# A change to a kernel

A Trainium2 kernel in raw Bass. Each change is traced through the code before it is run; then its result is given, and at the end why.

## The inputs

From the reference program:

~~~python
D_MODEL = 1024
BATCH = 1
SEQ = 256
DEPTH = 2
GRID_W = 64
CTX_LEN = 256
EPS = 1e-6
N_HEADS = 8
HEAD_DIM = 64
V_DIM = 2 * HEAD_DIM
QK_W = N_HEADS * 2 * HEAD_DIM
ATTN_W = N_HEADS * V_DIM
ROPE_HALF = HEAD_DIM // 2
ROPE_BASE = 10000.0
Q_BLOCK = 128
POOL_SIZES = (2, 4, 8, 16)
N_POOL_GROUPS = 4
POOL_W = D_MODEL
POOL_G = POOL_W // N_POOL_GROUPS
CONV_W = D_MODEL
CONV_K = 3
N_BRANCH = 3
N_MOD = 6
N_KEYS = 128
N_EXPERTS = N_KEYS * N_KEYS
PEER_HEADS = 8
PEER_TOPK = 16
PEER_QDIM = 256
PEER_HALF = PEER_QDIM // 2
PEER_CHUNK = 128
Q_OFF = 0
K_OFF = Q_OFF + QK_W
V_OFF = K_OFF + QK_W
POOL_OFF = V_OFF + ATTN_W
CIN_OFF = POOL_OFF + POOL_W
CB_OFF = CIN_OFF + CONV_W
CC_OFF = CB_OFF + CONV_W
GATE_OFF = CC_OFF + CONV_W
IN_W = GATE_OFF + N_BRANCH * D_MODEL
PLE_DIM = 256
MIX_WIDTH = D_MODEL
RET_HEAD_DIM = 128
RET_HEADS = (MIX_WIDTH // 2) // RET_HEAD_DIM
RET_WIDTH = RET_HEADS * RET_HEAD_DIM
MOBA_HEAD_DIM = 128
MOBA_WIDTH = MOBA_HEADS * MOBA_HEAD_DIM
def setup_inputs(seed=0):
    out = dict(first_inputs(seed))
    for name, value in second_inputs(seed + 1).items():
        if name != "x":
            out[name + "_2"] = value
    return out
def setup_inputs(seed=0):
    import zlib
    import numpy as np
    out = dict(_drawn_inputs(seed))
    spreads = {}
    factors = {'q_norm_g': 5.734,
     'k_norm_g': 5.631,
     'lam_vecs': 2.861,
     'attn_norm_g': 4.069,
     'pool_scale': 3.441,
     'norm_g_2': 2.954,
     'ret_norm_g_2': 6.261,
     'q_norm_g_2': 8.0,
     'k_norm_g_2': 8.0,
     'ple_norm_g_2': 15.82}
    for name, (base, spread) in spreads.items():
        noise = np.random.default_rng([zlib.crc32(name.encode()), seed]).standard_normal(out[name].shape)
        drawn = base * np.exp(spread * noise) if base else spread * noise
        out[name] = __import__('jax').numpy.asarray(drawn.astype(out[name].dtype))
    for name, factor in factors.items():
        out[name] = (out[name] * factor).astype(out[name].dtype)
    return out
~~~

## The kernel

This version passes the check below. Parts that the changes do not touch are left out, as marked.

~~~python
import math
from contextlib import ExitStack
import numpy as np
import concourse.bass as bass
from concourse import mybir
F32 = mybir.dt.float32
U32 = mybir.dt.uint32
ALU = mybir.AluOpType
ACT = mybir.ActivationFunctionType
AX_X = mybir.AxisListType.X
P = 128
BANK = 512
D = 1024
KC = D // P
SEQ = 256
# ... lines 16 to 21 left out
N_EXPERTS, N_KEYS = 16384, 128
PEER_HEADS, TOPK = 8, 16
STEPS = 2 * PEER_HEADS
# ... lines 25 to 29 left out
N_BUCKETS, MAX_DISTANCE = 32, 2048
# ... lines 31 to 39 left out
class Signal:
    def __init__(self, sem, counts, step):
        self.sem, self.counts, self.step, self.n = sem, counts, step, 0
    def inc(self, ins, *key):
        self.n += self.step
        ins.then_inc(self.sem, self.step)
        if key:
            self.counts.put(key, self.n)
        return self.n
class Lane:
    def __init__(self, name, e, ops, passed=None):
        self.name, self.e, self.ops = name, e, ops
        self.passed = {} if passed is None else passed
# ... lines 53 to 55 left out
    def inc(self, ins, *key):
        self.last = self.ops.inc(ins, *key)
    def until(self, signal, value):
        if self.passed.get(signal, 0) < value:
            self.e.wait_ge(signal.sem, value)
            self.passed[signal] = value
    def wait_ge(self, of, *key):
        signal = of.ops if isinstance(of, Lane) else of
        self.until(signal, signal.counts.at(key))
# ... lines 65 to 69 left out
    def mark(self, *key):
        self.ops.counts.put(key, max(self.ops.n, 1))
def alone(program):
    for _ in program:
        pass
def together(main, sides):
    def items():
        for first, last, program in sides:
# ... lines 78 to 81 left out
    for slot in main:
# ... lines 83 to 86 left out
class Kernel:
    def __init__(self, nc, ctx, counts, dram):
        self.nc, self.d, self.counts = nc, dram, counts
        def signal(name, step):
            return Signal(ctx.enter_context(nc.semaphore(name)), counts, step)
# ... lines 92 to 95 left out
        self.sp = Lane("sp", nc.sync, signal("sp_ops", 1))
        self.engines = (self.pe, self.act, self.dve, self.pool)
        self.w_in = [signal(f"weights_landed{s}", 16) for s in range(3)]
# ... lines 99 to 106 left out
        self.keys_in = signal("keys_landed", 16)
        self.ahead_in = signal("ahead_landed", 16)
        self.tables_in = signal("tables_landed", 16)
        self.p_in = signal("p_landed", 16)
        self.stored = signal("stored", 16)
        self.mods_out = [signal(f"mods_stored{g}", 16) for g in range(3)]
# ... lines 113 to 129 stand in the diff
        self.ident = sb("ident", P)
        self.rope = sb("rope", 2, 4, 32)
        self.small = sb("small", 640)
        self.tmp2 = sb("tmp2", 4, BANK)
        self.mrow = sb("mrow", BANK)
        self.smallu = sb("smallu", 96, dt=U32)
# ... lines 136 to 142 stand in the diff
    def ba(self, tile):
        return self.big[:, tile, 3 * D:4 * D]
# ... lines 145 to 149 left out
    def load_w(self, sp, s, parts, release, *key):
        if self.w_release[s]:
            sp.wait_ge(self.pe, *self.w_release[s])
        for dst, src in parts[:-1]:
            self.w_in[s].inc(sp.e.dma_start(dst, src))
        self.w_in[s].inc(sp.e.dma_start(*parts[-1]), "w", *key)
        self.w_release[s] = release
    def wk(self, s, kc=KC):
        return self.w[s][:, 0:kc * BANK].rearrange("p (k n) -> p k n", k=kc)
# ... lines 159 to 161 left out
    def linear_load(self, sp, name, c, source, kc=KC, last=0):
        self.load_w(sp, c % 2, [(self.wk(c % 2, kc), source(c))], (name, "mm", c, last), name, c)
    def linear_sp(self, sp, name, chunks, source, kc=KC, last=0):
        for c in range(chunks):
            self.linear_load(sp, name, c, source, kc, last)
    def linear_pe(self, pe, name, lhs, tiles, chunks, out, kc=KC, rows=P, flip=0, guard=None, beside=None):
        nb = len(tiles)
        for c in range(chunks):
            s = c % 2
            pe.wait_ge(self.w_in[s], "w", name, c)
# ... lines 172 to 182 left out
    def transposed_pe(self, pe, name, src, n_tiles, banks=8, ready=None):
        for tile in range(n_tiles):
            if ready:
                ready(tile)
            for half in range(2):
                i = 2 * tile + half
                if i >= banks:
                    pe.wait_ge(self.act, name, "turned", i - banks)
                for j in range(4):
                    ins = pe.e.transpose(self.ps[:, i % banks, j * P:(j + 1) * P], src(tile)[:, (4 * half + j) * P:(4 * half + j + 1) * P],
                                         self.ident[:, :])
                pe.inc(ins, name, "turn", i)
    def transposed_act(self, act, name, n_tiles, dst, banks=8):
        for i in range(2 * n_tiles):
            act.wait_ge(self.pe, name, "turn", i)
            tile, k0 = i // 2, 4 * (i % 2)
# ... lines 199 to 214 left out
    def norm_dve(self, dve, name, tiles, dst, slots, modulated):
        n = len(tiles)
        gain = None
        if slots is not None:
            gain, shift = self.bc[:, slots[0], :], self.bc[:, slots[2], :]
            dve.wait_ge(self.row_in[slots[0]], "row", name, 0)
        if modulated:
            dve.wait_ge(self.row_in[slots[1]], "row", name, 1)
            dve.wait_ge(self.row_in[slots[2]], "row", name, 2)
# ... lines 224 to 237 left out
    def expert_gain_dve(self, dve, name):
        gain = self.bc[:, 3, :]
        for i in range(3):
            dve.wait_ge(self.row_in[3 + i], "row", name, i)
        dve.inc(dve.x.scalar_tensor_tensor(out=gain, in0=self.bc[:, 4, :], scalar=1.0, in1=gain, op0=ALU.add, op1=ALU.mult))
# ... lines 243 to 257 left out
        dve.inc(dve.x.scalar_tensor_tensor(out=out, in0=self.h[:, tile, :], scalar=s, in1=self.bc[:, 3, :], op0=ALU.mult, op1=ALU.mult))
        dve.inc(dve.x.tensor_tensor(out, out, self.bc[:, 5, :], ALU.add), name, "normed", tile)
        if tile:
            dve.mark(name, "normed")
    def start_sp(self, sp):
# ... lines 263 to 266 left out
        for dst, src in [(self.rope[:, :, :, :], d["rope"]), (self.small[:, 312:316], d["mask"]),
                         (self.h[:, 0:2, :], d["x"].rearrange("b (t p) d -> p (b t) d", p=P))]:
            self.start_in.inc(sp.e.dma_start(dst, src))
        self.start_in.inc(sp.e.dma_start(self.h[:, 2:4, :], d["ctx"].rearrange("b (t p) d -> p (b t) d", p=P)), "start")
# ... lines 271 to 283 stand in the diff
        self.c_in.inc(sp.e.dma_start(self.small[:, 32:48].rearrange("p (k s) -> p k s", s=2), self.d["c_cols"]), "c")
        self.bmod_in.inc(sp.e.dma_start(self.ident[:, :], self.d["ident"]))
# ... lines 286 to 290 left out
    def mods_stored(self, sp, l, rows):
        for r in rows:
            for c in (2 * r, 2 * r + 1):
                sp.wait_ge(self.mods_out[(12 * l + c) % 3], "mods", 12 * l + c)
    def mod_pe(self, pe, n):
        cT, slot, bank = self.small[:, 32:48], self.mod_slot[n], 6 + n % 2
        w = self.wk(slot)
        pe.wait_ge(self.w_in[slot], "w", "mod", n)
# ... lines 299 to 310 left out
    def mod_turn_pe(self, pe, n):
        picked = self.ident[0:98, :].rearrange("p (g s) -> p g s", g=4)[:, :, 0:2]
        pe.wait_ge(self.act, "mod copied", n)
        ins = pe.e.matmul(self.ps[:, 6 + n % 2, P:P + 8], self.mrow[0:98, self.mod_place(n)], picked, start=True, stop=True)
        pe.inc(ins, "mod turned", n)
    def mod_out_act(self, act, n):
        l, c, at = n // 12, n % 12, self.mod_place(n)
        act.wait_ge(self.pe, "mod", n)
        if n >= 3:
            if (n - 3) % 12 < 4:
                act.wait_ge(self.pe, "mod turned", n - 3)
# ... lines 322 to 331 left out
    def mod_column_act(self, act, n):
        first = 32 * (n // 12) + 8 * (n % 12)
        act.wait_ge(self.pe, "mod turned", n)
# ... lines 335 to 340 left out
        dve.inc(dve.x.scalar_tensor_tensor(out=scale, in0=scale, scalar=1.0, in1=gain, op0=ALU.add, op1=ALU.mult), "mod gain", l)
# ... lines 342 to 431 left out
    def columns(self, name, l, c):
        return self.d[name][l, c].rearrange("p (k n) -> p k n", n=BANK)
# ... lines 434 to 437 left out
    def project_act(self, act, name, tiles, first, chunks, flip=0, beside=None):
# ... lines 439 to 498 left out
    def gated_sp(self, sp, l, branch, product, beside=None):
# ... lines 500 to 517 left out
    def gated_pe(self, pe, l, branch, tiles, product, beside=None):
# ... lines 519 to 553 left out
    def gated_act(self, act, l, branch, tiles, product, beside=None):
# ... lines 555 to 565 left out
    def gated_dve(self, dve, l, branch, tiles, product, first, scale_row=None, beside=None):
# ... lines 567 to 632 left out
        return dict(e=a[:, 0:1024].rearrange("p (i n) -> p i n", i=2), a=a[:, 1024:1536], aT=a[:, 1536:2048],
                    m=self.small[:, 96 + 8 * s:104 + 8 * s])
# ... lines 635 to 641 left out
        nu, total = len(units), len(units) * N_HEADS // 2
# ... lines 643 to 651 left out
        def scores(n):
            s, q = units[n % nu]
            pe.wait_ge(self.act, *key, "turned", n // nu, s, 1)
            if n >= 4:
                pe.wait_ge(self.act, *key, "o", n - 4)
            qkT = self.att_lane(s)
            for i in range(2):
                half = slice(64 * i, 64 * i + 64)
                ins = pe.e.matmul(self.ps[:, self.att_bank(n) + i, :], qkT[half, 0, q * P:(q + 1) * P], qkT[half, 1, :], start=True, stop=True)
            pe.inc(ins, *key, "scores", n)
# ... lines 662 to 691 left out
        nu, total = len(units), len(units) * N_HEADS // 2
# ... lines 693 to 732 left out
        bank = lambda n: 2 * ((n + 2) % 4)
# ... lines 734 to 744 left out
        key, total = ("att", l), len(units) * N_HEADS // 2
# ... lines 746 to 788 left out
    def residual_dve(self, dve, name, tiles, gate_rows, beside=None):
# ... lines 790 to 802 left out
    def mod_row(self, l, s, base=0):
        return lambda i: self.d["mods"][l, s:s + 1, (base + i) * D:(base + i + 1) * D]
# ... lines 805 to 873 left out
        pe.wait_ge(self.act, f"mT{l}", "turned", 2 * len(tiles) - 1)
# ... lines 875 to 1069 left out
        for turn in range(KC):
# ... lines 1071 to 1077 left out
        xT, place = self.aheadT(), self.ahead_place()
        proj_w, conv_w = self.ahead_w()
        for turn in range(KC):
# ... lines 1081 to 1102 left out
        for turn in range(KC):
# ... lines 1104 to 1126 left out
        for turn in range(KC):
# ... lines 1128 to 1139 left out
            dve.inc(dve.x.tensor_tensor(self.tmp2[:, 2, SEQ:2 * SEQ], y, place[1], ALU.mult), "ahead", "convolved", turn)
    def side_plan(self, name, stages, first, last):
        total = sum(time for _, time, _ in stages)
        plan, at, n = {"emptied": []}, first, 0
        for stage, time, by in stages:
# ... lines 1145 to 1149 left out
    def slot(self, name, stage, share, lag=0):
        at, length, _ = self.plans[name][stage]
# ... lines 1152 to 1155 left out
        use = self.plans[name][stage][2] + n
# ... lines 1157 to 1163 left out
    def side_linear_sp(self, sp, name, stage, chunks, source, slots=(0, 1)):
# ... lines 1165 to 1167 left out
    def side_linear_pe(self, pe, name, stage, chunks, lhs, slots=(0, 1), first=0, n_all=None):
# ... lines 1169 to 1198 left out
    def side_gated_pe(self, pe, name, stage, product, lhs, turned, ready=None):
# ... lines 1200 to 1248 left out
    def side_gated_dve(self, dve, name, stage, product, sg, merged, src, first, scale_row=None):
# ... lines 1250 to 1327 left out
        flat = self.big[:, :, :].rearrange("p a n -> p (a n)")
        early = flat[:, 12288:14336]
        tmp = self.tmp[:, :, :].rearrange("p a b -> p (a b)")
        w1 = self.w[1]
        turned = lambda a: a.rearrange("p (k t) -> p k t", k=KC)
        units = [w1[:, 1024 + 1024 * u:2048 + 1024 * u] for u in range(2)]
        return dict(early=turned(early), q=lambda i: early[:, i * D:(i + 1) * D], k=lambda i: self.big[:, 2 + i, 2 * D:3 * D],
                    v=lambda i: self.big[:, 2 + i, 3 * D:4 * D], xT=turned(self.tmp2[:, :, :].rearrange("p a b -> p (a b)")),
                    merged=[self.merged[:, 2 + i, :] for i in range(2)], sg=[tmp[:, i * BANK:(i + 1) * BANK] for i in range(2)],
                    gate=tmp[:, 1024:1280], y=tmp[:, 1280:1536], z=tmp[:, 1536:1536 + SEQ + 2],
                    convT=lambda k: self.big[:, 2 + k // 4, 2 * D + k % 4 * SEQ:2 * D + (k % 4 + 1) * SEQ], pooled_in=lambda i: self.big[:, 2 + i, 3 * D:4 * D],
                    band=early.rearrange("p (a w t) -> p a w t", a=2, w=4), row=self.bc[:, 5, :], taps=self.small[:, 288:312].rearrange("p (k t) -> p k t", t=3),
# ... lines 1340 to 1469 left out
        cols = lambda head: slice(head * P, (head + 1) * P)
# ... lines 1471 to 1478 left out
        def scores(u):
            head, i = u // 2, u % 2
            bank = self.side_take(pe, name, "att", 3 * head + 1 + i)
            pe.wait_ge(self.act, name, "qk turned", head)
            qkT = v["qkT"][head % 2]
            for a in range(2):
                half = slice(64 * a, 64 * a + 64)
                if a:
                    pe.wait_ge(pe, name, "half", u)
                ins = pe.e.matmul(self.ps[:, bank, a * SEQ:(a + 1) * SEQ], qkT[half, i * P:(i + 1) * P], qkT[half, SEQ:2 * SEQ], start=True, stop=True)
                pe.inc(ins, name, "scores" if a else "half", u)
# ... lines 1490 to 1516 left out
        bank = lambda u: self.side_bank(name, "att", 3 * (u // 2) + 1 + u % 2)
# ... lines 1518 to 1574 left out
        flat = self.xT[:, :, :].rearrange("p k n -> p (k n)")
# ... lines 1576 to 1602 left out
    def pairs(self, part):
        return slice(part % 4 * PART, part % 4 * PART + PART)
    def peer_sp(self, sp, l, stream, row):
        name = f"peer{l}{stream}"
        keys = self.peer_views()["keys"]
        for c in range(4):
            self.load_w(sp, c % 2, [(self.wk(c % 2), self.columns("peer_wq", l, c))], (name, "q", 4 * c + 3), name, c)
            if c == 1:
                sp.wait_ge(self.dve, f"norm2{l}{stream}", "normed")
                self.keys_in.inc(sp.e.dma_start(keys, self.d["keysT"][l]), name, "keys")
                self.load_row(sp, 0, row(5), name, "gate")
# ... lines 1614 to 1618 left out
        ready = (lambda tile: None) if stream else lambda tile: pe.wait_ge(self.dve, f"norm2{l}0", "normed", tile)
        self.transposed_pe(pe, f"{name} xT", lambda t: self.merged[:, t, :], 2, ready=ready)
        pe.wait_ge(self.act, f"{name} xT", "turned", 3)
        def query(i):
            c, g = i // 4, i % 4
            if not g:
                pe.wait_ge(self.w_in[c % 2], "w", name, c)
            if i >= 3:
                pe.wait_ge(self.act, name, "q out", i - 3)
            for k in range(KC):
                ins = pe.e.matmul(self.ps[:, 5 + i % 3, 0:256], self.wk(c % 2)[:, k, g * P:(g + 1) * P], p["xT"][:, k, :],
                                  start=k == 0, stop=k == KC - 1)
            pe.inc(ins, name, "q", i)
        def scores(step):
            tile, head = step // PEER_HEADS, step % PEER_HEADS
            pe.wait_ge(self.act, name, "q out", 2 * head + 1)
            pe.wait_ge(self.keys_in, name, "keys")
            if step:
                pe.wait_ge(self.dve, name, "ranked", step - 1)
            if step >= 2:
                pe.wait_ge(self.dve, name, "diag" if step % 2 else "eidxT", step // 2 - 1)
            for i in range(2):
                g = 2 * head + i
                ins = pe.e.matmul(p["score"][:, i * P:(i + 1) * P], p["qT"][:, tile, g, :], p["keys"][:, g * P:(g + 1) * P], start=True, stop=True)
            pe.inc(ins, name, "scores", step)
# ... lines 1644 to 1661 left out
        for at, (kind, e) in enumerate(self.peer_order()):
# ... lines 1663 to 1688 left out
    def peer_act(self, act, l, stream):
        name, p = f"peer{l}{stream}", self.peer_views()
        self.transposed_act(act, f"{name} xT", 2, p["xT"])
        for i in range(16):
            act.wait_ge(self.pe, name, "q", i)
            act.inc(act.e.copy(p["qT"][:, :, i, :], self.ps[:, 5 + i % 3, 0:256].rearrange("p (t n) -> p t n", t=2)), name, "q out", i)
            if i == 3:
                self.gate_exp_act(act, name, p, 0)
        for at, (kind, e) in enumerate(self.peer_order()):
            yield at
            if kind == "u":
                if e % TOPK == 11 and e // TOPK + 1 < STEPS:
                    self.gate_exp_act(act, name, p, e // TOPK + 1)
                if e % PART == PART - 1:
                    act.wait_ge(self.dve, name, "inner", e // PART)
                    if e >= PART:
                        act.wait_ge(self.pe, name, "weights turned", e // PART - 1)
                    act.inc(act.e.activation(p["g2"], p["g1"], ACT.Tanh), name, "tanh", e // PART)
# ... lines 1707 to 1710 left out
    def top16_dve(self, dve, s, scratch, best, idx):
        dve.inc(dve.x.max(best[:, 0:8], s))
        dve.inc(dve.x.max_index(idx[:, 0:8], best[:, 0:8], s))
        dve.inc(dve.e.match_replace(scratch, best[:, 0:8], s, -3.0e38))
        yield
        dve.inc(dve.x.max(best[:, 8:16], scratch))
        dve.inc(dve.x.max_index(idx[:, 8:16], best[:, 8:16], scratch))
    def route_dve(self, dve, l, name, p, step):
        tile, cols = step // PEER_HEADS, slice(step % PEER_HEADS * TOPK, step % PEER_HEADS * TOPK + TOPK)
# ... lines 1720 to 1781 left out
    def peer_dve(self, dve, l, stream, ahead=False):
        name, p = f"peer{l}{stream}", self.peer_views()
        dve.wait_ge(self.pe, f"{name} xT", "turn", 3)
# ... lines 1785 to 1789 left out
        routing = iter(())
        for at, (kind, e) in enumerate(self.peer_order()):
# ... lines 1792 to 1796 left out
            tile, part, step, k = e // P, e // PART, e // TOPK, e % TOPK
# ... lines 1798 to 1800 left out
            if k == 0:
                if step % 2:
                    dve.wait_ge(self.pe, name, "experts turned", part)
                    if part >= 2:
                        dve.wait_ge(self.pe, name, "sum", 16 * (part - 2) + 15)
                    dve.inc(dve.x.tensor_copy(p["eidxT"][part % 2], p["turnedE"]), name, "eidxT", part)
                alone(routing)
                routing = self.route_dve(dve, l, name, p, step + 1) if step + 1 < STEPS else iter(())
# ... lines 1809 to 1812 left out
            row = p["ring"][:, slot, :]
# ... lines 1814 to 1822 left out
    def peer_pool(self, pool, l, stream):
        name, p = f"peer{l}{stream}", self.peer_views()
        order, ring = self.peer_order(), self.ring_of(l, stream)
        for at, (kind, e) in enumerate(order):
            yield at
            tile, part, slot = e // P, e // PART, at % ring
            if at >= ring:
                before, b = order[at - ring]
                if before == "u":
                    pool.wait_ge(self.dve, name, "dot", b)
                else:
                    pool.wait_ge(self.pe, name, "sum", b // 2)
            if kind == "u":
                if e % TOPK == 0:
                    pool.wait_ge(self.dve, name, "experts", e // TOPK)
                table, index = self.d["u"], p["eidx"][tile][:, e % P:e % P + 1]
            else:
                if e % PART == 0:
                    pool.wait_ge(self.dve, name, "eidxT", part)
                i = 8 * (e % 4) + e % PART // 4
# ... lines 1843 to 1848 stand in the diff
        self.tables_in.inc(sp.e.dma_start(hot, self.d["bucket_hot"]))
        self.tables_in.inc(sp.e.dma_start(rel, self.d["rel_bias_2"]), "buckets")
# ... lines 1851 to 1853 left out
        turned = self.merged[:, 2:4, :]
        for qt in range(2):
            src = bass.AP(self.d["line"].tensor, SEQ - (qt + 1) * P, [[1, P], [BANK, 4], [1, SEQ]])
# ... lines 1857 to 1885 left out
    def second_setup_pool(self, pool):
        b4 = self.bias.rearrange("p (h q k) -> p h q k", h=4, q=2)
        for qt in range(2):
            pool.wait_ge(self.act, "bias", qt, 1)
            pool.inc(pool.e.affine_select(out=b4[:, :, qt, :], in_=b4[:, :, qt, :], compare_op=ALU.is_ge, fill=NEG_INF, base=qt * P,
                                          pattern=[[0, 4], [-1, SEQ]], channel_multiplier=1), "masked", qt)
    def in2_cols(self, c):
        part, turn, s = c // 4, (c % 4) // 2, c % 2
        first = turn * 2048 + part * 1024 + s * BANK
# ... lines 1895 to 1898 left out
    def second_sp(self, sp, i):
# ... lines 1900 to 1905 left out
        else:
            sp.wait_ge(self.dve, "qk ready", 0)
# ... lines 1908 to 2097 left out
    def heads2_act(self, act, i):
        for pair in range(RET_HEADS // 2):
# ... lines 2100 to 2114 left out
            for s in range(2):
                B = 4 * s
# ... lines 2117 to 2128 left out
    def heads2_dve(self, dve, i):
        for pair in range(RET_HEADS // 2):
            key = ("heads", i, pair)
            for s in range(2):
                B, cols = 4 * s, slice(pair * 1024 + s * 512, pair * 1024 + (s + 1) * 512)
                sT, sm = self.w[s][:, 2048:2560], self.w[s][:, 2560:3072]
                mx = self.small[:, 400 + 8 * s:408 + 8 * s]
                dve.wait_ge(self.pe, *key, "scores", s)
# ... lines 2137 to 2173 left out
    def ret_scaled_dve(self, dve, i, pair):
        dve.wait_ge(self.pool, "ret norm", i, pair, "rstd")
        for t in range(2):
            for s in range(2):
                first, n = pair * 256 + s * P, 384 + 4 * pair + 2 * t + s
# ... lines 2179 to 2186 left out
    def program_sp(self):
# ... lines 2188 to 2192 left out
        self.ahead_prep_sp(sp)
        self.peer_sp(sp, 0, 1, self.mod_row(0, 1))
# ... lines 2195 to 2201 stand in the diff
        self.stored.inc(sp.e.dma_start(self.d["out"].rearrange("b (t p) d -> p (b t) d", p=P), self.h[:, 0:2, :]), "out")
        sp.wait_ge(self.stored, "out")
    def program_pe(self):
# ... lines 2205 to 2208 left out
        self.ahead_prep_pe(pe)
        self.after(pe, "ahead ready")
# ... lines 2211 to 2217 stand in the diff
        self.second_pe(pe, 0)
        self.second_pe(pe, 1)
    def program_act(self):
# ... lines 2221 to 2229 left out
        together(self.peer_act(act, 0, 1), [(0, 512, self.ahead_act(act.beside()))])
        self.end(act, "peer01")
# ... lines 2232 to 2238 stand in the diff
        self.second_act(act, 1)
    def program_dve(self):
# ... lines 2241 to 2249 left out
        self.after(dve, "ahead ready")
        self.norm_dve(dve, "norm201", [2, 3], xn, (3, 4, 5), True)
        together(self.peer_dve(dve, 0, 1, True), [(0, 512, self.ahead_dve(dve.beside()))])
# ... lines 2253 to 2259 stand in the diff
    def program_pool(self):
# ... lines 2261 to 2267 left out
        self.norm_pool(pool, "norm201", 2)
# ... lines 2269 to 2275 stand in the diff
        self.second_pool(pool, 1)
# ... lines 2277 to 2288 left out
def tables():
# ... lines 2290 to 2294 left out
    pos = np.arange(SEQ)
# ... lines 2296 to 2315 left out
    half = N_BUCKETS // 2
# ... lines 2317 to 2323 left out
def host_arrays(inputs):
    a = {n: np.ascontiguousarray(inputs[n]) for n in DIRECT}
    for n in BY_COLUMNS:
        w = np.asarray(inputs[n])
        L, k, cols = w.shape
# ... lines 2329 to 2336 left out
    a["c_cols"] = np.ascontiguousarray(c.reshape(2, KC, P).transpose(2, 1, 0))
    a["norm1_cols"] = np.ascontiguousarray(np.asarray(a["norm1_g"]).reshape(2 * KC, P).T)
    a["conv_w"] = np.ascontiguousarray(np.asarray(inputs["conv_w"]).reshape(L, 3, KC, P).transpose(0, 3, 2, 1))
# ... lines 2340 to 2345 stand in the diff
    return a
def program(nc, arrays, known):
    dram = {n: nc.dram_tensor(f"in_{n}", a.shape, mybir.dt.from_np(a.dtype), kind="ExternalInput").ap() for n, a in arrays.items()}
    dram["mods"] = nc.dram_tensor("mods", (2, 2, 6 * D), F32).ap()
    dram["ahead"] = nc.dram_tensor("ahead", (NT, P, 4 * D), F32).ap()
    dram["ahead_conv"] = nc.dram_tensor("ahead_conv", (KC, P, SEQ), F32).ap()
    dram["line"] = nc.dram_tensor("line", (4, BANK), F32).ap()
    dram["out"] = nc.dram_tensor("out_0", (1, SEQ, D), F32, kind="ExternalOutput").ap()
# ... lines 2354 to 2367 left out
~~~

## The check

Each version is built for the chip and then run in the instruction-level simulator with its race detector on. The run must end, and the outputs must be finite and agree with the reference within bounds. A version can fail by a data race, a semaphore race, a deadlock, NaN or inf, wrong values, a read of memory that it has not written, or a refusal by the build. The simulator fills memory that was never written with NaN and refuses most reads of bytes that still belong to an earlier tile.

## Change 1, to the kernel above

~~~diff
--- before.py
+++ after.py
@@ -113,17 +113,20 @@
         self.proj_out = signal("proj_stored", 16)
         self.conv_out_sem = signal("conv_stored", 16)
         self.gathered = [signal(f"gathered{s}", 16) for s in range(RING)]
+        self.streamed = [signal(f"streamed{s}", 16) for s in range(9)]
+        self.gate_in = signal("expert_gate_landed", 16)
         self.w_release, self.mod_slot = [None, None, None], {}
         self.plans, self.beside_call = {}, {}
         self.slots = {ring: {row: at % ring for at, row in enumerate(self.peer_order())} for ring in (RING, RING_BESIDE)}
         def sb(name, *shape, dt=F32):
             return ctx.enter_context(nc.sbuf_tensor(name, [P, *shape], dt))
         self.h = sb("h", 4, D)
-        self.xT = sb("xT", KC, BANK)
+        self.arena = sb("arena", 24 * D)
+        self.xT = self.arena[:, 0:4 * D].rearrange("p (k n) -> p k n", k=KC)
+        self.bb = self.arena[:, 4 * D:8 * D]
+        self.big = self.arena[:, 8 * D:24 * D].rearrange("p (a n) -> p a n", a=4)
         self.w = [sb(f"w{s}", KC * BANK) for s in range(2)]
-        self.big = sb("big", 4, 4 * D)
         self.merged = sb("merged", 4, D)
-        self.bb = sb("bb", 16 * 256)
         self.bc = sb("bc", 6, D)
         self.w.append(self.bc[:, 0:4, :].rearrange("p a b -> p (a b)"))
         self.tmp = sb("tmp", 4, BANK)
@@ -136,7 +139,8 @@
         self.ps = ctx.enter_context(nc.psum_tensor("ps", [P, 8, BANK], F32))
         self.minus_half = self.small[:, 0:1]
         self.root_2_pi = self.small[:, 1:2]
-        self.iota = self.small[:, 48:64]
+        self.keys_iota = sb("keys_iota", N_KEYS)
+        self.iota = self.keys_iota[:, 0:TOPK]
         self.mcol = self.small[:, 320:384]
     def side_lanes(self):
         return [e.beside() for e in (self.pe, self.act, self.dve, self.pool, self.sp)]
@@ -271,13 +275,14 @@
         self.mod_load(sp, 2, 2)
         self.mod_load(sp, 3, 1)
     def start_pool(self, pool):
-        pool.inc(pool.e.iota(self.smallu[:, 64:80], pattern=[[1, TOPK]], base=0, channel_multiplier=0), "iota")
+        numbers = self.arena[:, 0:N_KEYS].bitcast(U32)
+        pool.inc(pool.e.iota(numbers, pattern=[[1, N_KEYS]], base=0, channel_multiplier=0), "iota")
     def start_dve(self, dve):
         dve.inc(dve.e.memset(self.minus_half, -0.5))
         dve.inc(dve.e.memset(self.root_2_pi, ROOT))
         dve.inc(dve.e.memset(self.ps[:, 6:8, 0:P], 0.0))
         dve.wait_ge(self.pool, "iota")
-        dve.inc(dve.e.tensor_copy(self.iota, self.smallu[:, 64:80]))
+        dve.inc(dve.e.tensor_copy(self.keys_iota[:, :], self.arena[:, 0:N_KEYS].bitcast(U32)))
     def mod_place(self, n):
         return slice((1 + n % 3) * P, (2 + n % 3) * P)
     def mods_start_sp(self, sp):
@@ -1843,6 +1848,351 @@
                 table, index = self.d["v"], p["eidxT"][part % 2][:, i:i + 1]
             ins = pool.e.indirect_dma_start(p["ring"][:, slot, :], None, table, bass.IndirectOffsetOnAxis(index, 0))
             self.gathered[slot].inc(ins, name, kind, e)
+    def dense_views(self, l, stream):
+        flat = self.arena
+        pairs = lambda first: [flat[:, first + P * t:first + P * (t + 1)] for t in range(2)]
+        low, late = self.dense_first(l, stream)
+        held = self.bc[:, 3, 0:768].rearrange("p (i t) -> p i t", i=3)
+        hot = lambda first: flat[:, first:first + BANK].rearrange("p (i k j) -> p i k j", i=2, k=TOPK)
+        slots = [self.bc[:, 0, :], self.bc[:, 1, :], self.bc[:, 2, :], flat[:, 3 * D:4 * D], flat[:, 0:D], flat[:, D:2 * D], self.bc[:, 4, :]]
+        if (l, stream) == (0, 1):
+            slots += [self.tmp[:, 2 * a:2 * a + 2, :].rearrange("p a b -> p (a b)") for a in range(2)]
+        if (l, stream) == (1, 0):
+            slots += [self.h[:, 2 + a, :] for a in range(2)]
+        return dict(picked=flat[:, 0:512].rearrange("p (t i k) -> p t i k", t=2, i=2), top=pairs(512), gates=pairs(768), cand=flat[:, 1024:1280],
+                    cand2=flat[:, 1280:1536], hot=hot(1536), hot2=hot(2048), s2=flat[:, 2560:2816], best=flat[:, 2816:2848],
+                    idxf=flat[:, 2848:2880], ab=flat[:, 2880:2912], pos2=flat[:, 2912:2944].bitcast(U32), sums=flat[:, 2944:2960],
+                    idx=self.smallu[:, 0:32], pos=self.smallu[:, 32:48], low=low, late=late, held=held, slots=slots,
+                    keys=self.bc[:, 3:5, :].rearrange("p a b -> p (a b)"), qT=self.bb.rearrange("p (t g n) -> p t g n", t=2, g=16),
+                    xT=self.merged[:, 0:2, :].rearrange("p a b -> p (a b)").rearrange("p (k t) -> p k t", k=KC),
+                    score=[self.ps[:, 2 + a, 0:256] for a in range(2)],
+                    hots=[self.bc[:, 1 + a, 0:768] for a in range(2)])
+    def dense_first(self, l, stream):
+        return (8, True) if (l, stream) == (0, 0) else (32, False)
+    def dense_unit(self, l, stream, i1):
+        low, late = self.dense_first(l, stream)
+        if i1 >= 64:
+            return 8 + i1 - 64
+        return low + i1
+    def dense_slab(self, unit, n=1):
+        return self.arena[:, 256 * unit:256 * (unit + n)]
+    def dense_items(self, l, stream):
+        low, late = self.dense_first(l, stream)
+        early = list(range(24, 64)) if late else list(range(64))
+        items, at = [], 0
+        for step in range(STEPS):
+            items.append(("scores", step, 0.3))
+            until = len(early) * (step + 1) // STEPS
+            for r in range(4):
+                items.append(("route", step, 2.0))
+                upto = at + (until - at + 3 - r) // (4 - r)
+                items += [("u", i, 0.05) for i in early[at:upto]]
+                at = upto
+        items += [("turn", 0, 0.5), ("turn", 1, 1.5)]
+        u = lambda i: ("u", i, 1.73)
+        v = lambda i: ("v", i, 1.73)
+        def groups(chunk, beside, time):
+            out, done = [], 0
+            for n in range(64):
+                out.append(("group", (chunk, n), time))
+                upto = len(beside) * (n + 1) // 64
+                out += beside[done:upto]
+                done = upto
+            return out
+        if late:
+            items += [u(i) for i in range(24)]
+            items += groups(0, [], 1.3)
+            for i in range(64):
+                items += [v(i), u(64 + i)]
+            items += groups(1, [], 1.3)
+        else:
+            items += groups(0, [u(i) for i in range(64, 88)], 0.65)
+            for i in range(40):
+                items += [v(i), u(88 + i)]
+            items += groups(1, [v(i) for i in range(40, 64)], 0.65)
+        items += [v(i) for i in range(64, 128)]
+        total = sum(time for _, _, time in items)
+        out, now = [], 0
+        for kind, n, time in items:
+            out.append((512 * now / total, kind, n))
+            now += time
+        return out
+    def dense_stream(self, l, stream):
+        items, p = self.dense_items(l, stream), self.dense_views(l, stream)
+        first = [k for at, k, n in items if k in ("turn", "u", "v")].index("turn")
+        after = [0, 6, 4, 5] + list(range(7, len(p["slots"])))
+        out, held, k = [], {}, 0
+        for at, kind, n in items:
+            if kind in ("u", "v"):
+                slot = k % 4 if k < first else after[(k - first) % len(after)]
+                out.append((kind, n, slot, held.get(slot)))
+                held[slot] = (kind, n, at)
+                k += 1
+        return out
+    def dense_slots(self, l, stream):
+        return {(kind, n): slot for kind, n, slot, _ in self.dense_stream(l, stream)}
+    def dense_sp(self, sp, l, stream):
+        name = f"peer{l}{stream}"
+        for c in range(4):
+            self.load_w(sp, c % 2, [(self.wk(c % 2), self.columns("peer_wq", l, c))], (name, "q", 4 * c + 3), name, c)
+            if c == 1:
+                sp.wait_ge(self.dve, f"norm2{l}{stream}", "normed")
+                self.keys_in.inc(sp.e.dma_start(self.dense_views(l, stream)["keys"], self.d["keysT"][l]), name, "keys")
+    def dense_pool(self, pool, l, stream):
+        name, p = f"peer{l}{stream}", self.dense_views(l, stream)
+        pool.wait_ge(self.dve, f"norm2{l}{stream}", "normed")
+        turned = False
+        for kind, n, slot, before in self.dense_stream(l, stream):
+            if before is not None:
+                yield before[2]
+                pool.wait_ge(self.pe, name, before[0], before[1])
+            elif slot in (4, 5, 6):
+                pool.wait_ge(self.pe, name, "indices turned", 1)
+            src = self.d["uT"][l * N_KEYS + n, :, :] if kind == "u" else self.d["v"][l * N_EXPERTS + n * N_KEYS:l * N_EXPERTS + (n + 1) * N_KEYS, :]
+            self.streamed[slot].inc(pool.e.dma_start(p["slots"][slot], src), name, "landed", kind, n)
+        self.mods_stored(pool, l, [5])
+        pool.wait_ge(self.dve, name, "hots", 1, 63)
+        row = self.mod_row(l, stream)(5)
+        self.gate_in.inc(pool.e.dma_start(self.bc[:, 3, :], row.broadcast_to((P, D))), name, "gate")
+    def dense_hid(self, n, early):
+        return self.ps[:, n % 2, 0:256] if early else self.ps[:, 4, 0:256]
+    def dense_group(self, chunk, n):
+        return self.ps[:, 4, 0:256] if chunk else self.ps[:, 2 + n % 2, 0:256]
+    def dense_pe(self, pe, l, stream):
+        name, p = f"peer{l}{stream}", self.dense_views(l, stream)
+        slots, items = self.dense_slots(l, stream), self.dense_items(l, stream)
+        if stream:
+            pe.wait_ge(self.dve, f"norm2{l}{stream}", "normed")
+        ready = (lambda tile: None) if stream else lambda tile: pe.wait_ge(self.dve, f"norm2{l}0", "normed", tile)
+        self.transposed_pe(pe, f"{name} xT", lambda t: self.merged[:, t, :], 2, ready=ready)
+        pe.wait_ge(self.act, f"{name} xT", "turned", 3)
+        def query(i):
+            c, g = i // 4, i % 4
+            if not g:
+                pe.wait_ge(self.w_in[c % 2], "w", name, c)
+            if i >= 3:
+                pe.wait_ge(self.act, name, "q out", i - 3)
+            for k in range(KC):
+                ins = pe.e.matmul(self.ps[:, 5 + i % 3, 0:256], self.wk(c % 2)[:, k, g * P:(g + 1) * P], p["xT"][:, k, :],
+                                  start=k == 0, stop=k == KC - 1)
+            pe.inc(ins, name, "q", i)
+        def scores(step):
+            tile, head = step // PEER_HEADS, step % PEER_HEADS
+            pe.wait_ge(self.act, name, "q out", 2 * head + 1)
+            pe.wait_ge(self.keys_in, name, "keys")
+            if step >= 2:
+                pe.wait_ge(self.dve, name, "ranked", step - 2)
+            for i in range(2):
+                g = 2 * head + i
+                ins = pe.e.matmul(p["score"][step % 2][:, i * P:(i + 1) * P], p["qT"][:, tile, g, :], p["keys"][:, g * P:(g + 1) * P],
+                                  start=True, stop=True)
+            pe.inc(ins, name, "scores", step)
+        for i in range(2):
+            query(i)
+        scores(0)
+        for i in range(2, 6):
+            query(i)
+        scores(1)
+        for i in range(6, 16):
+            query(i)
+        users, early, n_early, passed = [], True, 0, []
+        first_v = next(n for _, kind, n in items if kind == "v")
+        last_v = [n for _, kind, n in items if kind == "v"][-1]
+        for at, kind, n in items:
+            yield at
+            if kind == "scores" and 1 <= n < STEPS - 1:
+                scores(n + 1)
+            elif kind == "u":
+                pe.wait_ge(self.streamed[slots["u", n]], name, "landed", "u", n)
+                back = 2 if early else 1
+                if len(users) >= back:
+                    pe.wait_ge(self.act, name, "hid", users[-back])
+                w = p["slots"][slots["u", n]].rearrange("p (k n) -> p k n", k=KC)
+                hid = self.dense_hid(len(users), early)
+                for k in range(KC):
+                    ins = pe.e.matmul(hid, w[:, k, :], p["xT"][:, k, :], start=k == 0, stop=k == KC - 1)
+                pe.inc(ins, name, "u", n)
+                users.append(n)
+            elif kind == "turn":
+                pe.wait_ge(self.dve, name, "gates", n)
+                for i in range(3):
+                    src = p["gates"][n] if i == 2 else p["picked"][:, n, i, :]
+                    ins = pe.e.transpose(self.ps[:, 2 + n, i * P:(i + 1) * P], src, self.ident[:, :])
+                pe.inc(ins, name, "indices turned", n)
+            elif kind == "group":
+                chunk, g = n
+                pe.wait_ge(self.dve, name, "hots", chunk, g)
+                if chunk:
+                    if g:
+                        pe.wait_ge(self.dve, name, "weights", 1, g - 1)
+                    else:
+                        pe.wait_ge(self.act, name, "hid", users[-1])
+                elif g >= 2:
+                    pe.wait_ge(self.dve, name, "weights", 0, g - 2)
+                else:
+                    pe.wait_ge(self.act, name, "indices", 1)
+                out, hots = self.dense_group(chunk, g), p["hots"][g % 2]
+                for j in range(4):
+                    ins = pe.e.matmul(out[:, 64 * j:64 * j + 64], hots[:, P * j:P * j + P], hots[:, BANK + 64 * j:BANK + 64 * j + 64], start=True, stop=True)
+                pe.inc(ins, name, "group", chunk, g)
+            elif kind == "v":
+                if n == first_v:
+                    early = False
+                    pe.wait_ge(self.act, name, "hid", users[-1])
+                pe.wait_ge(self.dve, name, "weights", n // 64, 63)
+                pe.wait_ge(self.streamed[slots["v", n]], name, "landed", "v", n)
+                w = self.dense_slab(self.dense_unit(l, stream, n))
+                for tile in range(2):
+                    for half in range(2):
+                        ins = pe.e.matmul(self.ps[:, 2 * tile + half, :], w[:, tile * P:(tile + 1) * P],
+                                          p["slots"][slots["v", n]][:, half * BANK:(half + 1) * BANK], start=n == first_v, stop=n == last_v)
+                pe.inc(ins, name, "v", n)
+    def dense_act(self, act, l, stream):
+        name, p = f"peer{l}{stream}", self.dense_views(l, stream)
+        act.wait_ge(self.pe, f"{name} xT", "turn", 3)
+        for i in range(4):
+            tile, k0 = i // 2, 4 * (i % 2)
+            act.inc(act.e.copy(p["xT"][:, k0:k0 + 4, tile * P:(tile + 1) * P],
+                               self.ps[:, i, :].rearrange("p (k t) -> p k t", k=4)), f"{name} xT", "turned", i)
+        for i in range(16):
+            act.wait_ge(self.pe, name, "q", i)
+            act.inc(act.e.copy(p["qT"][:, :, i, :], self.ps[:, 5 + i % 3, 0:256].rearrange("p (t n) -> p t n", t=2)), name, "q out", i)
+        n_u, early = 0, True
+        first_v = next(n for _, kind, n in self.dense_items(l, stream) if kind == "v")
+        for at, kind, n in self.dense_items(l, stream):
+            yield at
+            if kind == "u":
+                unit = self.dense_unit(l, stream, n)
+                act.wait_ge(self.pe, name, "u", n)
+                if n >= 64:
+                    under = unit - p["low"]
+                    if 0 <= under < 64:
+                        act.wait_ge(self.pe, name, "v", under)
+                if unit < 32:
+                    act.wait_ge(self.pe, name, "indices turned", 1)
+                func = ACT.Copy if p["late"] and unit >= 32 and n < 64 else ACT.Gelu_apprx_tanh
+                act.inc(act.e.activation(self.dense_slab(unit), self.dense_hid(n_u, early), func), name, "hid", n)
+                n_u += 1
+            elif kind == "route" and n in (PEER_HEADS, STEPS - 1):
+                pass
+            elif kind == "scores" and n == PEER_HEADS + 1:
+                self.dense_exp_act(act, name, p, 0)
+            elif kind == "turn":
+                if n == 0:
+                    self.dense_exp_act(act, name, p, 1)
+                act.wait_ge(self.pe, name, "indices turned", n)
+                act.inc(act.e.copy(p["held"][:, :, n * P:(n + 1) * P], self.ps[:, 2 + n, 0:3 * P].rearrange("p (i t) -> p i t", i=3)), name, "indices", n)
+                if n and p["late"]:
+                    for q in range(10):
+                        slab = self.dense_slab(32 + 4 * q, 4)
+                        act.inc(act.x.activation(slab, slab, ACT.Gelu_apprx_tanh))
+            elif kind == "v" and n == first_v:
+                early = False
+            if kind == "group" and n == (0, 0):
+                act.mark(name, "gelus")
+    def dense_exp_act(self, act, name, p, tile):
+        act.wait_ge(self.dve, name, "shifted", tile)
+        act.inc(act.e.activation(p["gates"][tile], p["gates"][tile], ACT.Exp), name, "gate exps", tile)
+    def dense_route_dve(self, dve, name, p, step):
+        tile, cols = step // PEER_HEADS, slice(step % PEER_HEADS * TOPK, step % PEER_HEADS * TOPK + TOPK)
+        dve.wait_ge(self.pe, name, "scores", step)
+        for i in range(2):
+            yield from self.top16_dve(dve, p["score"][step % 2][:, i * P:(i + 1) * P], p["s2"][:, i * P:(i + 1) * P], p["best"][:, 16 * i:16 * i + 16],
+                                      p["idx"][:, 16 * i:16 * i + 16])
+            if i:
+                dve.mark(name, "ranked", step)
+            yield
+        dve.inc(dve.x.tensor_copy(p["idxf"], p["idx"]))
+        c3 = p["cand"].rearrange("p (a b) -> p a b", a=TOPK)
+        dve.inc(dve.x.tensor_tensor(c3, p["best"][:, 0:16].unsqueeze(2).broadcast_to((P, 16, 16)),
+                                    p["best"][:, 16:32].unsqueeze(1).broadcast_to((P, 16, 16)), ALU.add))
+        yield
+        yield from self.top16_dve(dve, p["cand"], p["cand2"], p["top"][tile][:, cols], p["pos"])
+        yield
+        dve.inc(dve.x.tensor_scalar(p["pos2"][:, 0:16], p["pos"], 4, None, ALU.logical_shift_right))
+        dve.inc(dve.x.tensor_scalar(p["pos2"][:, 16:32], p["pos"], 15, None, ALU.bitwise_and))
+        dve.inc(dve.x.tensor_copy(p["ab"], p["pos2"]))
+        yield
+        ab4 = p["ab"].rearrange("p (i k) -> p i k", i=2).unsqueeze(3).broadcast_to((P, 2, TOPK, TOPK))
+        io4 = self.iota.unsqueeze(1).unsqueeze(1).broadcast_to((P, 2, TOPK, TOPK))
+        ix4 = p["idxf"].rearrange("p (i j) -> p i j", i=2).unsqueeze(2).broadcast_to((P, 2, TOPK, TOPK))
+        dve.inc(dve.x.tensor_tensor(p["hot"], ab4, io4, ALU.is_equal))
+        dve.inc(dve.x.tensor_tensor(p["hot2"], p["hot"], ix4, ALU.mult))
+        yield
+        dve.inc(dve.x.reduce_sum(p["picked"][:, tile, :, cols], p["hot2"], AX_X), name, "experts", step)
+    def dense_shift_dve(self, dve, name, p, tile):
+        top = p["top"][tile].rearrange("p (h k) -> p h k", k=TOPK)
+        gates = p["gates"][tile].rearrange("p (h k) -> p h k", k=TOPK)
+        dve.inc(dve.x.tensor_tensor(gates, top, top[:, :, 0:1].broadcast_to((P, PEER_HEADS, TOPK)), ALU.subtract), name, "shifted", tile)
+    def dense_gates_dve(self, dve, name, p, tile):
+        gates = p["gates"][tile].rearrange("p (h k) -> p h k", k=TOPK)
+        sums = p["sums"][:, 8 * tile:8 * tile + 8]
+        dve.wait_ge(self.act, name, "gate exps", tile)
+        dve.inc(dve.x.reduce_sum(sums, gates, AX_X))
+        dve.inc(dve.x.reciprocal(sums, sums))
+        dve.inc(dve.x.tensor_tensor(gates, gates, sums.unsqueeze(2).broadcast_to((P, PEER_HEADS, TOPK)), ALU.mult), name, "gates", tile)
+    def dense_hots_dve(self, dve, name, p, chunk, g):
+        hots = p["hots"][g % 2]
+        if chunk or g >= 2:
+            dve.wait_ge(self.pe, name, "group", *((chunk, g - 2) if g >= 2 else (0, 62 + g)))
+        for j in range(4):
+            t = 4 * g + j
+            i1, i2, gate = (p["held"][:, i, t:t + 1] for i in range(3))
+            dve.e.tensor_scalar(hots[:, P * j:P * j + P], self.keys_iota[:, :], i2, gate, ALU.is_equal, ALU.mult)
+            ins = dve.e.tensor_scalar(hots[:, BANK + 64 * j:BANK + 64 * j + 64], self.keys_iota[:, 64 * chunk:64 * chunk + 64], i1, None, ALU.is_equal)
+        dve.inc(ins, name, "hots", chunk, g)
+    def dense_weights_dve(self, dve, l, stream, name, p, chunk, g):
+        if g == 0:
+            dve.wait_ge(self.act, name, "gelus")
+            users = [n for _, kind, n in self.dense_items(l, stream) if kind == "u" and n // 64 == chunk]
+            dve.wait_ge(self.act, name, "hid", users[-1])
+        unit = self.dense_unit(l, stream, 64 * chunk)
+        w = self.dense_slab(unit, 64).rearrange("p (c t) -> p t c", t=256)[:, 4 * g:4 * g + 4, :]
+        dve.wait_ge(self.pe, name, "group", chunk, g)
+        dve.inc(dve.e.tensor_tensor(w, self.dense_group(chunk, g).rearrange("p (t c) -> p t c", t=4), w, ALU.mult), name, "weights", chunk, g)
+    def dense_dve(self, dve, l, stream, ahead=False):
+        name, p = f"peer{l}{stream}", self.dense_views(l, stream)
+        dve.wait_ge(self.pe, f"{name} xT", "turn", 3)
+        if ahead:
+            dve.inc(dve.x.memset(self.bc[:, 5, BANK:BANK + SEQ + 2], 0.0))
+        routing, pending = iter(()), None
+        for at, kind, n in self.dense_items(l, stream):
+            yield at
+            if kind == "scores":
+                alone(routing)
+                if n == PEER_HEADS:
+                    self.dense_shift_dve(dve, name, p, 0)
+                if n == PEER_HEADS + 2:
+                    self.dense_gates_dve(dve, name, p, 0)
+                routing = self.dense_route_dve(dve, name, p, n)
+            elif kind == "route":
+                for _ in range(2):
+                    next(routing, None)
+            elif kind == "turn" and n == 0:
+                alone(routing)
+                self.dense_shift_dve(dve, name, p, 1)
+                self.dense_gates_dve(dve, name, p, 1)
+            elif kind == "turn":
+                dve.wait_ge(self.act, name, "indices", 1)
+            elif kind == "group":
+                chunk, g = n
+                if g == 0:
+                    for a in range(2):
+                        self.dense_hots_dve(dve, name, p, chunk, a)
+                self.dense_weights_dve(dve, l, stream, name, p, chunk, g)
+                if g + 2 < 64:
+                    self.dense_hots_dve(dve, name, p, chunk, g + 2)
+        dve.wait_ge(self.gate_in, name, "gate")
+        dve.wait_ge(self.pe, name, "v", [n for _, kind, n in self.dense_items(l, stream) if kind == "v"][-1])
+        for tile in range(2):
+            for half in range(2):
+                cols, t = slice(half * BANK, (half + 1) * BANK), self.bc[:, 1 + tile, half * BANK:(half + 1) * BANK]
+                dve.inc(dve.e.tensor_tensor(t, self.ps[:, 2 * tile + half, :], self.bc[:, 3, cols], ALU.mult))
+        for tile in range(2):
+            for half in range(2):
+                cols, t = slice(half * BANK, (half + 1) * BANK), self.bc[:, 1 + tile, half * BANK:(half + 1) * BANK]
+                hh = self.h[:, 2 * stream + tile, cols]
+                dve.inc(dve.x.tensor_tensor(hh, hh, t, ALU.add))
     def bias_sp(self, sp):
         hot, rel = self.tmp[0:N_BUCKETS, 2, :], self.small[0:N_BUCKETS, 32:36]
         self.after(sp, "attended1")
@@ -2195,7 +2545,7 @@
         alone(self.ahead_sp(sp))
         self.layer1_sp(sp)
         self.bias_sp(sp)
-        self.peer_sp(sp, 1, 0, self.mod_row(1, 0))
+        self.dense_sp(sp, 1, 0)
         self.second_sp(sp, 0)
         self.second_sp(sp, 1)
         sp.wait_ge(self.dve, "end", "second1", "dve")
@@ -2211,7 +2561,7 @@
         together(self.peer_pe(pe, 0, 1), [(0, 512, self.ahead_pe(pe.beside()))])
         self.end(pe, "peer01")
         self.layer1_pe(pe)
-        alone(self.peer_pe(pe, 1, 0))
+        alone(self.dense_pe(pe, 1, 0))
         self.end(pe, "peer10")
         self.second_setup_pe(pe)
         pe.wait_ge(self.act, "bias", 1, 1)
@@ -2232,7 +2582,7 @@
         self.layer1_act(act)
         self.after(act, "mixed1")
         act.wait_ge(self.stored, "line stored")
-        alone(self.peer_act(act, 1, 0))
+        alone(self.dense_act(act, 1, 0))
         self.end(act, "peer10")
         self.second_setup_act(act)
         self.second_act(act, 0)
@@ -2253,7 +2603,7 @@
         self.end(dve, "peer01")
         self.layer1_dve(dve)
         self.after(dve, "mixed1")
-        alone(self.peer_dve(dve, 1, 0))
+        alone(self.dense_dve(dve, 1, 0))
         self.end(dve, "peer10")
         self.second_dve(dve, 0)
         self.second_dve(dve, 1)
@@ -2269,7 +2619,7 @@
         alone(self.peer_pool(pool, 0, 1))
         self.end(pool, "peer01")
         self.layer1_pool(pool)
-        alone(self.peer_pool(pool, 1, 0))
+        alone(self.dense_pool(pool, 1, 0))
         self.end(pool, "peer10")
         self.second_setup_pool(pool)
         self.second_pool(pool, 0)
@@ -2340,6 +2690,8 @@
     keys = np.asarray(inputs["peer_keys"]).reshape(L, 2 * PEER_HEADS, N_KEYS, P)
     a["keysT"] = np.ascontiguousarray(keys.transpose(0, 3, 1, 2)).reshape(L, P, -1)
     a["u"] = np.ascontiguousarray(inputs["peer_u"]).reshape(L * N_EXPERTS, D)
+    u = np.asarray(inputs["peer_u"]).reshape(L, N_KEYS, N_KEYS, KC, P).transpose(0, 1, 4, 3, 2)
+    a["uT"] = np.ascontiguousarray(u).reshape(L * N_KEYS, P, D)
     a["v"] = np.ascontiguousarray(inputs["peer_v"]).reshape(L * N_EXPERTS, D)
     a["pT"] = np.ascontiguousarray(np.asarray(inputs["p_2"])[:, 0].transpose(0, 2, 1))
     a.update(tables())
~~~

### Trace

1. The hunks, in order.
   - Signals `streamed[0..8]` and `gate_in`. A buffer `arena` of 24·D floats now holds `xT` (floats 0–4095), `bb` (4096–8191) and `big` (8192–24575).
   - `keys_iota` [P,128]; `iota` becomes its first 16 columns.
   - `start_pool`/`start_dve`: the iota goes through arena floats 0–127 and is copied to `keys_iota`.
   - The `dense_*` family: views over arena, `bc`, `tmp`, `h`, `merged`; PSUM banks 0–7; keys "scores", "ranked", "gates", "indices turned", "group", "hots", "weights", "u", "v".
   - The programs: `peer_*` for (1,0) becomes `dense_*` on all five lanes.
   - Host: `uT` of shape (L·128, P, D).

2. Space. `xT` 16 KiB, `big` 64 KiB and `bb` 16 KiB were separate and now share 96 KiB in `arena`. Only `keys_iota`, 512 bytes, is new. Growth is small.

3. Iota. `numbers` is written by pool and read by dve after `dve.wait_ge(self.pool, "iota")`. `keys_iota` is written once by dve, and its later readers in `dense_hots_dve` are dve too. Closed for the new readers by the waits on dve's own count that `dve.x` makes in between.

4. Slots for (1,0). The list has 7 entries plus `h[:,2]` and `h[:,3]`, 9 in all, matching `range(9)`. `late` is False, so `early` is 0..63, four per step. All 64 come before the turn, so k = 0..63 use slots 0..3. From k = 64 on, `after` = [0,6,4,5,7,8]. Is a slot refilled while PE reads it? `pool.wait_ge(self.pe, name, before[0], before[1])` precedes each refill. First uses of 4, 5 and 6 wait for "indices turned" 1; first uses of 7 and 8 follow those on the pool queue. Each slot has its own semaphore with one DMA in flight, as the Trainium skill's DMA page asks.

5. Units. n < 64 maps to 32+n, i.e. 32..95; n ≥ 64 maps to 8..71. Slot 3 is floats 3072–4095, units 12–15, which u 68..71 overwrite. Act waits "indices turned" 1 when `unit < 32`, and PE issues that turn after all early u matmuls. PE completes matmuls in program order, so this closes. Units 16–31 are `qT`, last read by `scores(15)`, also before the turn. For n = 88, unit 32, `under` is 0 and act waits "v" 0; PE's items are v(0), u(88), so no cycle.

6. `xT` in `merged`. PE transposes from `merged`, then act waits "turn" 3 before copying back over it. Banks 0–3 are read there, and PE waits "turned" 3 before queries use 5, 6, 7 and scores use 2. Closed.

7. Score banks. `score` is bank 2 for even steps and bank 3 for odd. `scores(step)` waits "ranked" step−2.
   - `scores(0)` and `scores(1)` come before the loop. Item ("scores", 1) issues `scores(2)`, which waits "ranked" 0.
   - Item ("scores", 8) issues `scores(9)`, waiting "ranked" 7.
   - Item ("scores", 14) issues `scores(15)` into bank 3, waiting "ranked" 13. Item ("scores", 15) issues nothing, since `1 <= n < STEPS - 1`.
   
   "ranked" is marked after the second half's `match_replace`, the last PSUM read of a step. Among the scores themselves the banks are safe.

8. The turn. PE then meets ("turn", 0): `pe.wait_ge(self.dve, name, "gates", n)`, then three transposes into `self.ps[:, 2 + n, i * P:(i + 1) * P]`, bank 2, columns 0–383. Who last read bank 2? Dve, in routing of step 14: `max`, `max_index` and `match_replace` on `p["score"][0]`, columns 0–255. Does "gates" 0 come after that? In `dense_dve`, `if n == PEER_HEADS + 2` calls `dense_gates_dve(..., 0)` at item ("scores", 10), before route 10 is started. Its count is therefore below that of "ranked" 13, which PE has already passed. `until` then emits no wait at all.

9. Could another wait carry the order indirectly? After `scores(15)`, PE executes u 56..63.
   - Each waits `streamed`, whose DMA pool issues after PE's own "u" of four slots before. No dve wait lies there after the norm.
   - Each waits act "hid". Act's items by then include only `dense_exp_act(..., 0)` at ("scores", 9), which waits "shifted" 0, counted before route step 8.
   - Act waits "shifted" 1 only at its own turn 0, after hid 63.
   
   Nothing links PE at turn 0 to dve having finished "ranked" 14. The source of the transposes is `picked` of tile 0, finished by "experts" 7, so nothing about the data holds PE back either.

10. Does the later turn differ? ("turn", 1) waits "gates" 1, computed after `alone(routing)` of step 15, and writes bank 3. That is ordered after every score read. The hole is turn 0 alone: a TensorE write to bank 2 against VectorE reads of the same bytes, unordered. The Trainium skill's PSUM page says the engines must be kept apart per bank and quadrant, and that the chip does not arbitrate.

11. The indices copy. Act waits "indices turned" n and writes `held` in `bc[:,3]`, over `keys`. All `scores` precede turn 0 on PE. Closed.

12. Groups. Hots go into `bc[:,1]` and `bc[:,2]`, which were slots 1 and 2. Dve waits "indices" 1, which follows all early u's. Refill for g ≥ 2 waits "group" g−2. Chunk 0 groups use banks 2 and 3, waiting "indices" 1 and then "weights" g−2. Chunk 1 uses bank 4, waiting hid of u 127 and then "weights" g−1. The scalars `held[:, i, t:t+1]` are [P,1] fp32 in SBUF, legal for the Vector engine.

13. V sums. The first v waits hid of 87 for banks 0 and 1, and "weights" 0,63 for banks 2 and 3. `start` is set once per bank with a full 512-column output. Dve reads them after the last "v". The gate row overwrites `held` after "hots" 1,63. Closed.

14. Weighing. The lines left out cover who else uses `h[:,2:4]` or the `bc` rows later, and they cannot be judged. The printed lines show one certain missing edge: turn 0 on bank 2 has no order against dve's step 14 ranking. A detector of unordered accesses meets it on every schedule. The forecast is a data race on PSUM bank 2.

Verdict before the run: it fails with a data race (chance of passing: 8 in 100).

### Result

The version failed with a data race.

~~~text
PsumBankConflict: PSUM bank conflict (core 0): PE WRITE(ps) and the earlier DVE READ(ps) both use PSUM bank 2, partitions 0-31, and nothing orders them: the earlier instruction is DVE instruction #3106 and engine PE is only synchronized with DVE instructions through #3085.
Prior Instruction I-16974 : DVE MatchReplace out=[dt.float32@arena_set+2688:[[24576, 128], [1, 128]]] in=[dt.float32@arena_set+2832:[[24576, 128], [1, 8]], dt.float32@ps_set+1152:[[4096, 128], [1, 128]]] imm_value=-3e+38  update:S[dve_ops]++1
Current Instruction I-6987 :  PE Matmult out=[dt.float32@ps_set+1024:[[4096, 128], [1, 128]]] in=[dt.float32@ident_set:[[128, 128], [1, 128]], dt.float32@arena_set:[[24576, 128], [1, 128]]] start_tensor_calc=True stop_tensor_calc=True is_transpose=True tile_size=(128, 128) tile_position=(0, 0) 
~~~

## Trying a fix

Steps 8 to 10 already found this. PE's transpose into `ps` +1024 is turn 0; DVE #3106 is the second-half `match_replace` of step 14, reading +1152 in bank 2. PE had DVE's count only through #3085. Turn 0 must also wait for "ranked" 14; "gates" 1 already covers turn 1.

~~~diff
--- before.py
+++ after.py
@@ -2015,4 +2015,5 @@
                 users.append(n)
             elif kind == "turn":
+                pe.wait_ge(self.dve, name, "ranked", STEPS - 2 + n)
                 pe.wait_ge(self.dve, name, "gates", n)
                 for i in range(3):
~~~

Turn 0 now follows the last `match_replace` on bank 2, and turn 1 follows that on bank 3. No cycle arises: `scores(14)` and `scores(15)` are issued before the turns, and ranking waits for nothing later on PE. No buffer or semaphore is added. The printed group, v and gate-row edges appear closed. The risk is a second fault behind this one, in the reuse of `bc`, `h` or `arena` by left-out second-block lines. Chance of passing: 66 in 100.

The patched version passed the check.

The run confirms that the added wait closes the conflict and that no second fault shows in the simulator; the patched version was not run on a chip. The patch cures the fault: turn 0 gives up any overlap with step 14's ranking, and at n = 1 the wait adds nothing. Putting turn 0 and act's copy of it in bank 4, idle at that point in the printed items, would be another place to mend, untested.

## Why change 1 failed

What decides the case is that a wait on an older event of an engine says nothing of its later reads, and `until` drops such a wait once a higher count has been passed. The Trainium skill's PSUM page gives the rule broken: a TensorE write and a VectorE read must not meet in one bank and quadrant, whichever columns they touch. Before the change the printed `scores` used one score area and waited for "ranked" of step − 1. The transposes could also overwrite scores not yet read, so a chip can be harmed (not run).

The trace in hindsight. The trace's forecast was right. Step 8 decided it, by comparing the count behind "gates" 0 with "ranked" 13; step 9 ruled out an indirect order through the streamed loads or act. Step 9 names only `picked` as the source of the transposes: the third one reads `p["gates"][0]`, which is finished at "gates" 0, so it does not hold PE back either. Step 10's "same bytes" holds for the three transposes together (columns 0 to 383 against 0 to 255), while the reported pair shares only the bank. Step 3 needs those waits of `dve.x`: the same lane alone would not close it. Step 14 left open who else uses `h[:,2:4]` and the `bc` rows in left-out lines; the patched version's pass in the simulator settles that for the checker only.

To carry over. When a stage reuses a PSUM bank of an earlier stage, compare the semaphore count of the wait at the hand-over with the other engine's last access to that bank, because a wait on an older event of the same engine may already be satisfied and emit nothing.
